# A change to a kernel

A Trainium2 kernel in Tile for eight cores. Each change is traced through the code before it is run; then its result is given, and at the end why.

## The inputs

From the reference program:

~~~python
D_MODEL = 1024
BATCH = 1
SEQ = 1024
DEPTH = 2
ALPHA = (2 * DEPTH) ** 0.25
BETA = (8 * DEPTH) ** -0.25
N_EVEN = (DEPTH + 1) // 2
N_ODD = DEPTH // 2
CHUNK = 128
A_WIDTH = D_MODEL // 2
A_GROUPS = 4
A_GROUP_DIM = A_WIDTH // A_GROUPS
B_HEADS = 8
B_KV_HEADS = 2
B_HEAD_DIM = (D_MODEL // 2) // B_HEADS
CMP_STRIDE = 16
CMP_BLOCK = 2 * CMP_STRIDE
SEL_BLOCK = 64
N_SELECT = 16
WINDOW = 512
Q_BLOCK = 128
N_BUCKETS = 32
MAX_DISTANCE = 1024
CONV_WIDTH = 31
FFN_HIDDEN = ((8 * D_MODEL // 3 + 255) // 256) * 256
PROJ_WIDTH = 2 * A_WIDTH + B_HEADS * B_HEAD_DIM + 6 * B_KV_HEADS * B_HEAD_DIM + 3 * B_HEADS
NEG_INF = -1e30
FORCE = 1e9
kernel_name = "hybrid_gmlp_nsa_conformer_deepnorm"
~~~

The reference program's inputs, by name, type and shape, before any split over the cores:

~~~text
x: bfloat16 [1, 1024, 1024]
rel_bias: bfloat16 [32, 8]
hyb_w_in: bfloat16 [1, 1024, 2328]
hyb_w_out: bfloat16 [1, 1024, 1024]
gmlp_ln_g: bfloat16 [1, 512]
gmlp_ln_b: bfloat16 [1, 512]
gmlp_w_s: bfloat16 [1, 4, 128, 128]
gmlp_b_s: bfloat16 [1, 4, 128]
cmp_pe_k: bfloat16 [1, 32, 64]
cmp_w1_k: bfloat16 [1, 2048, 64]
cmp_w2_k: bfloat16 [1, 64, 64]
cmp_pe_v: bfloat16 [1, 32, 64]
cmp_w1_v: bfloat16 [1, 2048, 64]
cmp_w2_v: bfloat16 [1, 64, 64]
conv_w_in: bfloat16 [1, 1024, 2048]
conv_b_in: bfloat16 [1, 2048]
conv_dw_w: bfloat16 [1, 31, 1024]
conv_dw_b: bfloat16 [1, 1024]
conv_ln_g: bfloat16 [1, 1024]
conv_ln_b: bfloat16 [1, 1024]
conv_w_out: bfloat16 [1, 1024, 1024]
conv_b_out: bfloat16 [1, 1024]
ffn_w_gate: bfloat16 [2, 1024, 2816]
ffn_w_up: bfloat16 [2, 1024, 2816]
ffn_w_down: bfloat16 [2, 2816, 1024]
norm_mix_g: bfloat16 [2, 1024]
norm_mix_b: bfloat16 [2, 1024]
norm_ffn_g: bfloat16 [2, 1024]
norm_ffn_b: bfloat16 [2, 1024]
~~~

## The kernel

This version passes the check below. Lines that stand in the diff are not repeated here, as marked.

~~~python
import numpy as np
import ml_dtypes
import concourse.bass as bass
import concourse.tile as tile
from concourse import mybir
from concourse.masks import make_identity
AF = mybir.ActivationFunctionType
ALU = mybir.AluOpType
AX = mybir.AxisListType
BF = mybir.dt.bfloat16
F32 = mybir.dt.float32
P = 128
D = 1024
T = 1024
HID = 2816
ALPHA = 4 ** 0.25
EPS = 1e-5
MASK = -1e30
FLOOR = -1e29
BUCKET_START = [0, 1, 2, 3, 4, 5, 6, 7, 8, 9, 10, 11, 12, 13, 14, 15, 16, 21, 27, 35, 46, 59, 77, 99,
                128, 166, 216, 280, 363, 470, 609, 790]
WIN = 512
L_S = 1151
L_W = 767
L_C = 2016
OFF_G, OFF_W, OFF_C = 0, L_S, L_S + L_W
L_ALL = 8 * 512
def input_shard_spec():
    return {"rel_bias": (None, ("core_a", "core_b", "hbm"))}
def _one_hot():
    starts = np.array(BUCKET_START)
    oh = np.zeros((33, L_ALL), np.float32)
    def put(off, dists, limit=None):
        for n, d in enumerate(dists):
            if d < 0 or (limit is not None and d >= limit):
                oh[32, off + n] = 1.0
            else:
                oh[np.searchsorted(starts, d, side="right") - 1, off + n] = 1.0
    put(OFF_G, 1023 - np.arange(L_S))
    put(OFF_W, 639 - np.arange(L_W), WIN)
    put(OFF_C, 992 - np.arange(L_C))
    return oh.astype(ml_dtypes.bfloat16)
def kernel(tc, ins, outs):
    nc = tc.nc
    groups = [list(range(8))]
    pid = nc.partition_id()
    order = tc.manual_schedule(engines={mybir.EngineType.SP})
    order.__enter__()
    x = ins["x"][0]
    w_in = ins["hyb_w_in"][0]
    oh_dram = nc.inline_tensor(_one_hot(), name="bucket_onehot")
    gtab = nc.dram_tensor("gtab", [8, 512], BF)
    const = tc.alloc_tile_pool(name="const", bufs=1)
    ring = tc.alloc_tile_pool(name="ring", bufs=9)
    work = tc.alloc_tile_pool(name="work", bufs=2)
    psA = tc.alloc_tile_pool(name="psA", bufs=4, space=bass.MemoryType.PSUM)
    psT = tc.alloc_tile_pool(name="psT", bufs=2, space=bass.MemoryType.PSUM)
    after_dep = mybir.DependencyInfo(mybir.DependencyClass.NoSync, mybir.DependencyReason.SCHED_ONLY)
    sync_dep = mybir.DependencyInfo(mybir.DependencyClass.Sync, mybir.DependencyReason.DATA)
    w_dmas, hold = [], []
    def wtile(src, kt, n, depth=3):
        t = ring.tile([P, kt, n], BF, name="wt", tag="wt")
        d = nc.sync.dma_start(t[:], src)
        for h in hold:
            tc.add_manual_dep(d.ins, h.name, sync_dep, reason="leave the queues to the exchange")
        hold.clear()
        if len(w_dmas) >= depth:
            tc.add_manual_dep(d.ins, w_dmas[-depth].ins.name, sync_dep, reason="bounded prefetch depth")
        w_dmas.append(d)
        return t
    ident = const.tile([P, P], BF, name="ident")
    make_identity(nc, ident[:])
    ident_a = const.tile([P, P], BF, name="ident_a")
    nc.vector.tensor_scalar(ident_a[:], ident[:], ALPHA, None, ALU.mult)
    flip = const.tile([P, P], BF, name="flip")
    nc.gpsimd.memset(flip[:], 0.0)
    nc.gpsimd.affine_select(out=flip[:], in_=flip[:], pattern=[[1, P]], compare_op=ALU.not_equal, fill=1.0, base=-127,
                            channel_multiplier=1)
    ones = const.tile([P, P], BF, name="ones")
# ... lines 80 to 91 stand in the diff
    xo = att.tile([P, D], BF, name="xo")
    nc.sync.dma_start(xo[:], x[bass.ds(pid * P, P), :])
    w_qkv = [wtile(w_in_k[:, :, lo:lo + n], 8, n) for lo, n in ((1024, 512), (1536, 512))]
    early = tc.alloc_tile_pool(name="early", bufs=1)
    oh = early.tile([33, L_ALL], BF, name="oh")
    nc.sync.dma_start(oh[:], oh_dram[:, :])
    tbl = att.tile([33, 1], BF, name="tbl")
    nc.vector.memset(tbl[32:33, :], MASK)
    nc.sync.dma_start(tbl[0:32, :], ins["rel_bias"][:, :])
    w_qkv.append(wtile(w_in_k[:, :, 2048:2328], 8, 280))
    def cols(name, layer, lo, n):
# ... lines 103 to 113 stand in the diff
    send = att.tile([P, 8, BLK], BF, name="send")
    rcv = att.tile([P, 8, BLK], BF, name="rcv")
    nc.gpsimd.memset(send[:, :, V_S + 64:V_S + 65], 1.0)
    nc.gpsimd.memset(send[:, :, V_W + 64:BLK], 1.0)
    for c, n in ((0, 512), (1, 512), (2, 280)):
        ps = psA.tile([P, 512], F32, name="psa", tag="a")
        for k in range(8):
            nc.tensor.matmul(ps[:, 0:n], xoT[:, k, :], w_qkv[c][:, k, :], start=(k == 0), stop=(k == 7))
        if c == 0:
            nc.vector.tensor_scalar(send[:, :, Q_:Q_ + 64], ps[:].rearrange("p (s d) -> p s d", s=8), 0.125, None, ALU.mult)
        else:
            for q, off in enumerate((K_C, V_C, K_S, V_S) if c == 1 else (K_W, V_W)):
                dst = send[:, :, off:off + 64].rearrange("p (g s) d -> p g s d", g=2)
                src = ps[:, q * P:(q + 1) * P].rearrange("p (g d) -> p g d", g=2).unsqueeze(2).broadcast_to([P, 2, 4, 64])
                if q % 2:
                    nc.vector.tensor_copy(dst, src)
                else:
                    nc.scalar.copy(dst, src)
        if c == 2:
            nc.vector.tensor_copy(send[:, :, G_:G_ + 3], ps[:, 256:280].rearrange("p (s d) -> p s d", s=8))
    for b in range(2):
        ps = psA.tile([P, 512], F32, name="psa", tag="a")
        for r in range(4):
            c = b * 4 + r
            nc.tensor.matmul(ps[32 * r:32 * r + 32, :], tbl[:].broadcast_to([33, 32]), oh[:, c * 512:(c + 1) * 512], start=True,
                             stop=True, tile_position=(0, 32 * r))
        gs = work.tile([P, 512], BF, name="gs")
        nc.scalar.copy(gs[:], ps[:])
        nc.sync.dma_start(gtab[b * 4:b * 4 + 4, :], gs[0:P:32, :])
    gflat = gtab[:, :].flatten()
    def toeplitz(off, parts, step, n):
        a = gflat[off:off + n].unsqueeze(0).broadcast_to([parts, n])
        v = [list(p) for p in a.ap]
        v[0] = [step, parts]
        return bass.AP(tensor=a.tensor, offset=a.offset, ap=v)
    tab_s = att.tile([P, T], BF, name="tab_s")
    tab_w = att.tile([P, 640], BF, name="tab_w")
    tab_c = att.tile([63, T], BF, name="tab_c")
    nc.sync.dma_start(tab_s[:], toeplitz(OFF_G, P, 1, T))
    nc.sync.dma_start(tab_w[:], toeplitz(OFF_W, P, 1, 640))
    nc.sync.dma_start(tab_c[:], toeplitz(OFF_C, 63, 16, T))
    with tc.collective(replica_groups=groups, shared_outs=[rcv[:]], sems=1) as cc:
        (recv,) = cc.sems
        inc = cc.remote_dma_broadcast_einops(rcv[:], send[:], remote_sem=recv, rearrange="R p S f -> S p R f")
        cc.wait_inc(recv, inc, acquire=[rcv[:]])
    k_T = att.tile([P, T], BF, name="k_T")
    kv_c = att.tile([P, T + 32], BF, name="kv_c")
    q_s = att.tile([P, T], BF, name="q_s")
    q_w = att.tile([P, T], BF, name="q_w")
    nc.gpsimd.memset(q_s[64:128, :], 0.0)
    nc.gpsimd.memset(q_w[0:64, :], 0.0)
    pt = psT.tile([P, 8, P], BF, name="pst", tag="t")
    for i in range(8):
        t_ = nc.tensor.transpose(pt[0:64, i, :], rcv[:, i, Q_:Q_ + 64], flip[:], tile_position=(0, 0))
        nc.tensor.transpose(pt[64:128, i, :], rcv[:, i, Q_:Q_ + 64], flip[:], tile_position=(0, 64))
    hold.append(t_.ins)
    nc.vector.tensor_copy(q_s[0:64, :], pt[0:64].rearrange("p a b -> p (a b)"))
    nc.scalar.copy(q_w[64:128, :], pt[64:128].rearrange("p a b -> p (a b)"))
    pt = psT.tile([P, 8, P], BF, name="pst", tag="t")
    for i in range(8):
        nc.tensor.transpose(pt[:, i, :], rcv[:, i, K_S:K_S + P], ident[:])
    nc.vector.tensor_copy(k_T[:, 0:512], pt[:, 0:4].rearrange("p a b -> p (a b)"))
    nc.scalar.copy(k_T[:, 512:1024], pt[:, 4:8].rearrange("p a b -> p (a b)"))
    pt = psT.tile([P, 8, P], BF, name="pst", tag="t")
    for i in range(8):
        nc.tensor.transpose(pt[:, i, :], rcv[:, i, K_C:K_C + P], ident[:])
    nc.scalar.copy(kv_c[:, 0:T], pt[:].rearrange("p a b -> p (a b)"))
    gate = att.tile([P, 8, 3], F32, name="gate")
    nc.scalar.activation(gate[:], rcv[:, :, G_:G_ + 3], AF.Tanh, scale=0.5)
    nc.vector.tensor_scalar(gate[:], gate[:], 0.5, 0.5, ALU.mult, ALU.add)
    w1 = att.tile([P, 32, 64], BF, name="w1")
# ... lines 185 to 259 stand in the diff
    BR = {"s": (0, q_s, tab_s, V_S), "w": (1, q_w, tab_w, V_W)}
    def extent(i, nm):
        lo = 0 if nm == "s" else max(0, i - 4)
        return lo, i + 1 - lo
    def softmax_row(i):
        out = {}
        for nm, (b, qq, tab, _) in BR.items():
            j0, n = extent(i, nm)
            z = prob.tile([P, 8 if nm == "s" else 5, P], F32, name=f"z{nm}", tag=f"z{nm}")
            zf = z[:].rearrange("p a b -> p (a b)")
            off = (7 - i) * P if nm == "s" else (5 - n) * P
            for lo in range(0, n * P, 512):
                w = min(512, n * P - lo)
                ps = psA.tile([P, 512], F32, name="psa", tag="a")
                nc.tensor.matmul(ps[:, 0:w], qq[:, i * P:(i + 1) * P], k_T[:, j0 * P + lo:j0 * P + lo + w], start=True, stop=True)
                nc.vector.tensor_tensor_reduce(zf[:, lo:lo + w], ps[:, 0:w], tab[:, off + lo:off + lo + w], 1.0,
                                               m_all[:, i, b:b + 1] if lo else FLOOR, ALU.add, ALU.max, m_all[:, i, b:b + 1])
            out[nm] = zf, n
        nc.vector.tensor_scalar(negm[:, i, :], m_all[:, i, :], -1.0, None, ALU.mult)
        pr = {}
        for nm, (zf, n) in out.items():
            pq = prob.tile([P, 8 if nm == "s" else 5, P], BF, name=f"p{nm}", tag=f"p{nm}")
            nc.scalar.activation(pq[:].rearrange("p a b -> p (a b)")[:, 0:n * P], zf[:, 0:n * P], AF.Exp,
                                 bias=negm[:, i, BR[nm][0]:BR[nm][0] + 1])
            pr[nm] = pq
        return pr
    def weigh_row(i, pr, po):
        nc.tensor.matmul(po[:, i % 2, 0, :], pcT[:, i, :], v_c[:], start=True, stop=True)
        for nm, (b, _, _, vo) in BR.items():
            j0, n = extent(i, nm)
# ... lines 290 to 296 stand in the diff
    def outputs(i0, po):
        den = work.tile([P, 2, 3], F32, name="den")
        nc.vector.tensor_scalar(den[:], po[:, :, :, 64], 1e-30, None, ALU.max)
        nc.vector.reciprocal(den[:], den[:])
        nc.vector.tensor_tensor(den[:], den[:], gate[:, i0:i0 + 2, :], ALU.mult)
        br = work.tile([P, 2, 3, 64], F32, name="br")
# ... lines 303 to 310 stand in the diff
        nc.tensor.matmul(ps[:, i, 0:63], tab_c[:, (7 - i) * P:(8 - i) * P], ident[0:63, 0:63], start=False, stop=True)
    nc.vector.tensor_reduce(m_c[:], ps[:, :, 0:63], AX.X, ALU.max)
    nc.vector.tensor_scalar(m_c[:], m_c[:], FLOOR, -1.0, ALU.max, ALU.mult)
    zc = att.tile([P, 8, 63], F32, name="zcmp")
    nc.vector.tensor_tensor(zc[:], ps[:, :, 0:63], m_c[:].unsqueeze(2).broadcast_to([P, 8, 63]), ALU.add)
    pc = att.tile([P, 8, 64], BF, name="pc")
    nc.scalar.activation(pc[:, :, 0:63], zc[:], AF.Exp)
    pt = psT.tile([P, 8, P], BF, name="pst", tag="t")
    for i in range(8):
        nc.tensor.transpose(pt[0:63, i, :], pc[:, i, 0:63], flip[:])
    pcT = att.tile([63, 8, P], BF, name="pcT")
    nc.scalar.copy(pcT[:], pt[0:63])
    po = None
    for i in range(7, -1, -1):
# ... lines 325 to 391 stand in the diff
    def ln_T(y, g_row, b_row, func=None):
# ... lines 393 to 426 stand in the diff
            pg = psA.tile([P, 512], F32, name="psa", tag="a")
            pu = psA.tile([P, 512], F32, name="psa", tag="a")
            for ps, w in ((pg, wg), (pu, wu)):
                for q in range(kts):
                    for k in range(8):
                        nc.tensor.matmul(ps[:, q * P:(q + 1) * P], w[:, k, q * P:(q + 1) * P], xt[:, k, :], start=(k == 0),
                                         stop=(k == 7))
            if c == 0:
                residual(y, xt)
            sg = lat.tile([P, 512], F32, name="sg", tag="sg", bufs=2)
            nc.scalar.activation(sg[:, 0:n], pg[:, 0:n], AF.Silu)
            hT = lat.tile([P, 4, P], BF, name="hT", tag="hT", bufs=2)
            hi = nc.vector.tensor_tensor(hT[:, 0:kts, :], sg[:, 0:n].rearrange("p (q t) -> p q t", t=P),
                                         pu[:, 0:n].rearrange("p (q t) -> p q t", t=P), ALU.mult)
            if side:
                side(c, hi)
            if pend:
                down(*pend)
            pend = (c, hT, wd, kts)
        down(*pend)
    y = new_y()
    residual(y, xoT)
# ... lines 449 to 455 stand in the diff
    dve_diag = [(ct, tp) for ct in (2, 3, 4) for tp in range(31)]
    pool_diag = [(ct, tp) for ct in (5, 6, 7) for tp in range(0, 31, 4)]
    def make_diag(c, hi):
        for ct, tp in dve_diag[16 * c:16 * c + 16]:
            d = nc.vector.tensor_scalar(diag[ct][:, tp, :], ident[:], dwT[:, tp, ct:ct + 1], None, ALU.mult)
            tc.add_manual_dep(d.ins, hi.ins.name, after_dep, reason="beside the feed-forward")
        if c == 0:
            for ct, tp in pool_diag:
                n = min(4, 31 - tp)
                d = nc.gpsimd.tensor_tensor(diag[ct][:, tp:tp + n, :], ident[:].unsqueeze(1).broadcast_to([P, n, P]),
                                            dwT[:, tp:tp + n, ct:ct + 1].broadcast_to([P, n, P]), ALU.mult)
                tc.add_manual_dep(d.ins, hi.ins.name, sync_dep, reason="after the first norm")
    y = new_y()
    ffn(x1, 0, y, make_diag)
    x2 = ln_T(y, "norm_ffn_g0", "norm_ffn_b0")
# ... lines 471 to 478 stand in the diff
        pg = psA.tile([P, 4, P], F32, name="psa", tag="a")
# ... lines 480 to 486 stand in the diff
        nc.scalar.activation(th[:], pg[:], AF.Tanh, scale=0.5)
        nc.vector.scalar_tensor_tensor(hp[:, c4, 32:160], th[:], 1.0, pa[:], ALU.add, ALU.mult)
        hsend = cv.tile([P, 4, 30], BF, name=f"hsend{c}")
        nc.vector.tensor_copy(hsend[:], hp[:, c4, 130:160])
        halo = cv.tile([P, 9, 4, 30], BF, name=f"halo{c}")
        nc.gpsimd.memset(halo[:, 0], 0.0)
        hflat = halo[:].rearrange("p r k t -> p r (k t)")[:, 1:9, :]
        with tc.collective(replica_groups=groups, shared_outs=[hflat], sems=1) as cc:
            (recv,) = cc.sems
# ... lines 496 to 526 stand in the diff
    gbf = fin.tile([P, 2, D], BF, name="gbf")
    y = new_y()
    ffn(x3, 1, y)
    for j, nm in enumerate(("norm_ffn_g", "norm_ffn_b")):
        nc.sync.dma_start(gbf[:, j, :], ins[nm][1:2, :].broadcast_to([P, D]))
    mv, rs = ln_stats(y)
    zf = fin.tile([P, D], F32, name="zf")
    mine = fin.tile([P, D], BF, name="mine")
# ... lines 535 to 541 stand in the diff
        inc = cc.remote_dma_broadcast_einops(every[:], mine[:], remote_sem=recv, repeat="R p f -> S p R f")
        cc.wait_inc(recv, inc, acquire=[every[:]])
    nc.sync.dma_start(outs[0][0].rearrange("(r p) f -> p r f", p=P), every[:])
    order.__exit__(None, None, None)
    for pl in (fin, lat, psY, psT, psA, work, ring, const):
        pl.release()
~~~

## The check

Each version is built for the chip and then run in the instruction-level simulator with its race detector on. The run must end, and the outputs must be finite and agree with the reference within bounds. A version can fail by a data race, a semaphore race, a deadlock, NaN or inf, wrong values, a read of memory that it has not written, or a refusal by the build. The simulator fills memory that was never written with NaN and refuses most reads of bytes that still belong to an earlier tile. Tile gives a tile its slot at its first write; tiles of one tag take their slots in the order in which the code first writes them, while other ready work may be reordered; a deadlock over slots is found when the kernel is built.

## Change 1, to the kernel above

~~~diff
--- before.py
+++ after.py
@@ -80,12 +80,8 @@
     nc.vector.memset(ones[:], 1.0)
     identf = const.tile([P, P], F32, name="identf")
     nc.vector.tensor_copy(identf[:], ident[:])
-    mhalf = const.tile([P, 1], F32, name="mhalf")
-    nc.gpsimd.memset(mhalf[:], -0.5)
     def rsqrt_to(out, var):
-        tmp = work.tile([P, 1], F32, name="rs_tmp")
-        nc.vector.tensor_scalar(tmp[:], var, EPS, None, ALU.add)
-        nc.gpsimd.tensor_tensor(out, tmp[:], mhalf[:], ALU.pow)
+        nc.vector.tensor_scalar(out, var, EPS, -0.5, ALU.add, ALU.pow)
     att = tc.alloc_tile_pool(name="att", bufs=1)
     psS = tc.alloc_tile_pool(name="psS", bufs=2, space=bass.MemoryType.PSUM)
     w_in_k = w_in.rearrange("(k p) n -> p k n", p=P)
@@ -103,11 +99,41 @@
         return ins[name][layer].rearrange("(k p) n -> p k n", p=P)[:, :, lo:lo + n]
     w_uv = [None, None]
     w_uv[1] = wtile(w_in_k[:, :, 512:1024], 8, 512)
+    w2 = att.tile([P, 64], BF, name="w2")
+    nc.gpsimd.dma_start(w2[0:64, :], ins["cmp_w2_k"][0])
+    nc.gpsimd.dma_start(w2[64:128, :], ins["cmp_w2_v"][0])
+    pe = att.tile([32, 2, 64], BF, name="pe")
+    nc.gpsimd.dma_start(pe[:, 0, :], ins["cmp_pe_k"][0])
+    nc.gpsimd.dma_start(pe[:, 1, :], ins["cmp_pe_v"][0])
+    gln = att.tile([P, 2, 512], BF, name="gln")
+    nc.gpsimd.dma_start(gln[:, 0, :], ins["gmlp_ln_g"][0:1, :].broadcast_to([P, 512]))
+    nc.gpsimd.dma_start(gln[:, 1, :], ins["gmlp_ln_b"][0:1, :].broadcast_to([P, 512]))
+    wsn = att.tile([P, 4, P], BF, name="wsn")
+    nc.gpsimd.dma_start(wsn[:], ins["gmlp_w_s"][0].rearrange("g t s -> t g s"))
+    prm = const.tile([72, P], BF, name="prm")
+    rows = {}
+    n_rows = 0
+    for nm, ap in [("gmlp_b_s", ins["gmlp_b_s"][0])] + [
+            (f"{nm}{layer}", ins[nm][layer].rearrange("(k p) -> k p", p=P))
+            for nm, layer in (("norm_mix_g", 0), ("norm_mix_b", 0), ("norm_ffn_g", 0), ("norm_ffn_b", 0), ("conv_ln_g", 0),
+                              ("conv_ln_b", 0), ("norm_mix_g", 1), ("norm_mix_b", 1))]:
+        rows[nm] = n_rows
+        nc.gpsimd.dma_start(prm[n_rows:n_rows + ap.shape[0], :], ap)
+        n_rows += ap.shape[0]
+    dwr = [const.tile([124, P], BF, name=f"dwr{i}") for i in range(2)]
+    dw_rows = ins["conv_dw_w"][0].rearrange("t (k p) -> (t k) p", p=P)
+    for i in range(2):
+        nc.gpsimd.dma_start(dwr[i][:], dw_rows[i * 124:(i + 1) * 124, :])
+    brow = const.tile([P, 4 * D], BF, name="brow")
+    nc.gpsimd.memset(brow[:], 0.0)
+    for j, (nm, n) in enumerate((("conv_b_in", 2 * D), ("conv_b_out", D), ("conv_dw_b", D))):
+        o = (0, 2 * D, 3 * D)[j]
+        nc.gpsimd.dma_start(brow[0:1, o:o + n], ins[nm][:, :])
     def transpose_into(dst, src, n):
         pt = psT.tile([P, 8, P], BF, name="pst", tag="t")
         for k in range(n):
             nc.tensor.transpose(pt[:, k, :], src[:, k * P:(k + 1) * P], ident[:])
-        nc.vector.tensor_copy(dst, pt[:, 0:n, :])
+        return nc.vector.tensor_copy(dst, pt[:, 0:n, :])
     xoT = const.tile([P, 8, P], BF, name="xoT")
     transpose_into(xoT[:], xo, 8)
     K_S, K_W, K_C, V_C, Q_, V_S, V_W, G_, BLK = 0, 64, 128, 192, 256, 320, 385, 450, 456
@@ -185,75 +211,35 @@
     w1_d = nc.sync.dma_start(w1[0:64], ins["cmp_w1_k"][0].rearrange("(l d) o -> d l o", d=64))
     tc.add_manual_dep(w1_d.ins, hold.pop().name, sync_dep, reason="leave the queues to the exchange")
     nc.sync.dma_start(w1[64:128], ins["cmp_w1_v"][0].rearrange("(l d) o -> d l o", d=64))
-    w2 = att.tile([P, 64], BF, name="w2")
-    nc.sync.dma_start(w2[0:64, :], ins["cmp_w2_k"][0])
-    nc.sync.dma_start(w2[64:128, :], ins["cmp_w2_v"][0])
-    pe = att.tile([32, 2, 64], BF, name="pe")
-    nc.sync.dma_start(pe[:, 0, :], ins["cmp_pe_k"][0])
-    nc.sync.dma_start(pe[:, 1, :], ins["cmp_pe_v"][0])
     w_uv[0] = wtile(w_in_k[:, :, 0:512], 8, 512)
-    gln = att.tile([P, 2, 512], BF, name="gln")
-    nc.sync.dma_start(gln[:, 0, :], ins["gmlp_ln_g"][0:1, :].broadcast_to([P, 512]))
-    nc.sync.dma_start(gln[:, 1, :], ins["gmlp_ln_b"][0:1, :].broadcast_to([P, 512]))
-    wsn = att.tile([P, 4, P], BF, name="wsn")
-    nc.sync.dma_start(wsn[:], ins["gmlp_w_s"][0].rearrange("g t s -> t g s"))
-    prm = const.tile([72, P], BF, name="prm")
-    rows = {}
-    n_rows = 0
-    for nm, ap in [("gmlp_b_s", ins["gmlp_b_s"][0])] + [
-            (f"{nm}{layer}", ins[nm][layer].rearrange("(k p) -> k p", p=P))
-            for nm, layer in (("norm_mix_g", 0), ("norm_mix_b", 0), ("norm_ffn_g", 0), ("norm_ffn_b", 0), ("conv_ln_g", 0),
-                              ("conv_ln_b", 0), ("norm_mix_g", 1), ("norm_mix_b", 1))]:
-        rows[nm] = n_rows
-        nc.sync.dma_start(prm[n_rows:n_rows + ap.shape[0], :], ap)
-        n_rows += ap.shape[0]
-    dwr = [const.tile([124, P], BF, name=f"dwr{i}") for i in range(2)]
-    dw_rows = ins["conv_dw_w"][0].rearrange("t (k p) -> (t k) p", p=P)
-    for i in range(2):
-        nc.sync.dma_start(dwr[i][:], dw_rows[i * 124:(i + 1) * 124, :])
     w_o = [wtile(cols("hyb_w_out", 0, c * 512, 512), 8, 512) for c in range(2)]
-    brow = const.tile([1, 4 * D], BF, name="brow")
-    nc.sync.dma_start(brow[:, 0:2 * D], ins["conv_b_in"][:, :])
-    nc.sync.dma_start(brow[:, 2 * D:3 * D], ins["conv_b_out"][:, :])
-    nc.sync.dma_start(brow[:, 3 * D:4 * D], ins["conv_dw_b"][:, :])
     chunks = [(c * 512, min(512, HID - c * 512)) for c in range(6)]
     prmT = const.tile([P, 72], F32, name="prmT")
     dwT = const.tile([P, 31, 8], F32, name="dwT")
     wsT = att.tile([P, 4, P], BF, name="wsT")
+    def gelu(out, src, shape, nm, bias=None):
+        hz = work.tile(shape, F32, name=f"hz_{shape[1]}")
+        t = work.tile(shape, F32, name=f"gt_{shape[1]}")
+        if bias is None:
+            nc.scalar.mul(hz[:], src, 0.5)
+        else:
+            nc.vector.tensor_scalar(hz[:], src, bias, 0.5, ALU.add, ALU.mult)
+        nc.gpsimd.tensor_tensor(t[:], hz[:], hz[:], ALU.mult)
+        nc.gpsimd.tensor_scalar(t[:], t[:], 4 * 0.044715, 1.0, ALU.mult, ALU.add)
+        nc.gpsimd.tensor_tensor(t[:], t[:], hz[:], ALU.mult)
+        nc.scalar.activation(t[:], t[:], AF.Tanh, scale=2 * 0.7978845608028654)
+        nc.gpsimd.scalar_tensor_tensor(out, t[:], 1.0, hz[:], ALU.add, ALU.mult)
     uv = [None, None]
     def project_uv(c):
         ps = psA.tile([P, 512], F32, name="psa", tag="a")
         for k in range(8):
             nc.tensor.matmul(ps[:], xoT[:, k, :], w_uv[c][:, k, :], start=(k == 0), stop=(k == 7))
         uv[c] = att.tile([P, 512], F32, name=f"uv{c}")
-        nc.scalar.activation(uv[c][:], ps[:], AF.Gelu_apprx_tanh)
+        gelu(uv[c][:], ps[:], [P, 512], f"uv{c}")
     project_uv(1)
-    pt = psT.tile([P, 8, P], BF, name="pst", tag="t")
-    nc.tensor.transpose(pt[:, 0, 0:32], pe[:].rearrange("p a b -> p (a b)"), ident[0:32, 0:32])
-    nc.vector.tensor_copy(kv_c[:, T:T + 32], pt[:, 0, 0:32])
-    ps = psA.tile([P, 512], F32, name="psa", tag="a")
-    for l in range(32):
-        for half in range(2):
-            pr = slice(64 * half, 64 * half + 64)
-            nc.tensor.matmul(ps[pr, 0:65], w1[pr, l, :], kv_c[pr, l:l + 1025:16], start=(l == 0), stop=(l == 31),
-                             tile_position=(64 * half, 64 * half))
-    cb = att.tile([P, 1], F32, name="cb")
-    nc.vector.tensor_copy(cb[:], ps[:, 64:65])
-    h1 = att.tile([P, 63], BF, name="h1")
-    nc.scalar.activation(h1[:], ps[:, 0:63], AF.Gelu_apprx_tanh, bias=cb[:])
-    kcT = att.tile([P, 63], BF, name="kcT")
-    v_c = att.tile([63, 65], BF, name="v_c")
-    nc.gpsimd.memset(kcT[64:128, :], 0.0)
-    nc.gpsimd.memset(v_c[:, 64:65], 1.0)
-    ps = psA.tile([P, 512], F32, name="psa", tag="a")
-    nc.tensor.matmul(ps[0:64, 0:63], w2[0:64, :], h1[0:64, :], start=True, stop=True)
-    nc.vector.tensor_copy(kcT[0:64, :], ps[0:64, 0:63])
-    ps = psA.tile([P, 512], F32, name="psa", tag="a")
-    nc.tensor.matmul(ps[0:63, 0:64], h1[64:128, :], w2[64:128, :], start=True, stop=True)
-    nc.vector.tensor_copy(v_c[:, 0:64], ps[0:63, 0:64])
     o_all = const.tile([P, 8, 64], BF, name="o_all")
     early.release()
-    prob = tc.alloc_tile_pool(name="prob", bufs=2)
+    prob = tc.alloc_tile_pool(name="prob", bufs=3)
     m_all = att.tile([P, 8, 2], F32, name="m_all")
     negm = att.tile([P, 8, 2], F32, name="negm")
     m_c = att.tile([P, 8], F32, name="m_c")
@@ -290,7 +276,7 @@
             pt = psS.tile([P, 8, P], BF, name="ptp", tag="s")
             for j in range(n):
                 nc.tensor.transpose(pt[:, j, :], pr[nm][:, j, :], flip[:])
-            pT = prob.tile([P, 8 if nm == "s" else 5, P], BF, name=f"t{nm}", tag=f"t{nm}")
+            pT = prob.tile([P, 8 if nm == "s" else 5, P], BF, name=f"t{nm}", tag=f"t{nm}", bufs=2)
             (nc.scalar.copy if nm == "s" else nc.vector.tensor_copy)(pT[:, 0:n, :], pt[:, 0:n, :])
             for j in range(n):
                 nc.tensor.matmul(po[:, i % 2, 1 + b, :], pT[:, j, :], rcv[:, j0 + j, vo:vo + 65], start=(j == 0), stop=(j == n - 1))
@@ -303,8 +289,32 @@
         nc.vector.tensor_tensor(br[:], po[:, :, :, 0:64], den[:].unsqueeze(3).broadcast_to([P, 2, 3, 64]), ALU.mult)
         nc.gpsimd.tensor_tensor(br[:, :, 0, :], br[:, :, 0, :], br[:, :, 1, :], ALU.add)
         nc.gpsimd.tensor_tensor(o_all[:, i0:i0 + 2, :], br[:, :, 0, :], br[:, :, 2, :], ALU.add)
-    prs = {7: softmax_row(7)}
-    prs[6] = softmax_row(6)
+    prs = {i: softmax_row(i) for i in (7, 6)}
+    pt = psT.tile([P, 8, P], BF, name="pst", tag="t")
+    nc.tensor.transpose(pt[:, 0, 0:32], pe[:].rearrange("p a b -> p (a b)"), ident[0:32, 0:32])
+    nc.vector.tensor_copy(kv_c[:, T:T + 32], pt[:, 0, 0:32])
+    ps = psA.tile([P, 512], F32, name="psa", tag="a")
+    for l in range(32):
+        for half in range(2):
+            pr = slice(64 * half, 64 * half + 64)
+            nc.tensor.matmul(ps[pr, 0:65], w1[pr, l, :], kv_c[pr, l:l + 1025:16], start=(l == 0), stop=(l == 31),
+                             tile_position=(64 * half, 64 * half))
+    cb = att.tile([P, 1], F32, name="cb")
+    nc.vector.tensor_copy(cb[:], ps[:, 64:65])
+    h1 = att.tile([P, 63], BF, name="h1")
+    gelu(h1[:], ps[:, 0:63], [P, 63], "h1", cb[:])
+    kcT = att.tile([P, 63], BF, name="kcT")
+    v_c = att.tile([63, 65], BF, name="v_c")
+    nc.gpsimd.memset(kcT[64:128, :], 0.0)
+    nc.gpsimd.memset(v_c[:, 64:65], 1.0)
+    ps = psA.tile([P, 512], F32, name="psa", tag="a")
+    nc.tensor.matmul(ps[0:64, 0:63], w2[0:64, :], h1[0:64, :], start=True, stop=True)
+    nc.vector.tensor_copy(kcT[0:64, :], ps[0:64, 0:63])
+    ps = psA.tile([P, 512], F32, name="psa", tag="a")
+    nc.tensor.matmul(ps[0:63, 0:64], h1[64:128, :], w2[64:128, :], start=True, stop=True)
+    nc.vector.tensor_copy(v_c[:, 0:64], ps[0:63, 0:64])
+    prs[5] = softmax_row(5)
+    project_uv(0)
     ps = psA.tile([P, 8, 64], F32, name="psa", tag="a")
     for i in range(8):
         nc.tensor.matmul(ps[:, i, 0:63], q_s[:, i * P:(i + 1) * P], kcT[:], start=True, stop=False)
@@ -325,67 +335,67 @@
         if i % 2:
             po = psT.tile([P, 2, 3, 65], F32, name="po", tag="t")
         weigh_row(i, prs.pop(i), po)
-        if i >= 2:
-            prs[i - 2] = softmax_row(i - 2)
+        if i >= 3:
+            prs[i - 3] = softmax_row(i - 3)
         if i % 2 == 0:
             outputs(i, po)
-    project_uv(0)
-    pt = psT.tile([P, 8, P], BF, name="pst", tag="t")
-    nc.tensor.transpose(pt[:, 0, 0:n_rows], prm[0:n_rows, :], ident[0:n_rows, 0:n_rows])
-    nc.vector.tensor_copy(prmT[:, 0:n_rows], pt[:, 0, 0:n_rows])
-    pt = psT.tile([P, 8, P], BF, name="pst", tag="t")
-    for g in range(4):
-        nc.tensor.transpose(pt[:, g, :], wsn[:, g, :], ident[:])
-    nc.vector.tensor_copy(wsT[:], pt[:, 0:4, :])
-    nc.gpsimd.affine_select(out=wsT[:], in_=wsT[:], pattern=[[0, 4], [1, P]], compare_op=ALU.is_ge, fill=0.0, base=0,
-                            channel_multiplier=-1)
-    st = work.tile([P, 6], F32, name="st1")
-    mv = work.tile([P, 2], F32, name="mv")
-    rs = work.tile([P, 1], F32, name="rs")
-    nc.vector.bn_stats(st[:], uv[1][:])
-    nc.vector.bn_aggr(mv[:], st[:])
-    rsqrt_to(rs[:], mv[:, 1:2])
-    vf = att.tile([P, 512], F32, name="vf")
-    vz = att.tile([P, 512], BF, name="vz")
-    nc.vector.scalar_tensor_tensor(vf[:], uv[1][:], mv[:, 0:1], gln[:, 0, :], ALU.subtract, ALU.mult)
-    nc.vector.scalar_tensor_tensor(vz[:], vf[:], rs[:], gln[:, 1, :], ALU.mult, ALU.add)
-    ps = psA.tile([P, 512], F32, name="psa", tag="a")
-    for g in range(4):
-        nc.tensor.matmul(ps[:, g * P:(g + 1) * P], wsT[:, g, :], vz[:, g * P:(g + 1) * P], start=True, stop=True)
-    cat = att.tile([P, 512], BF, name="cat")
-    r0 = rows["gmlp_b_s"]
-    for g in range(4):
-        gs_ = slice(g * P, (g + 1) * P)
-        nc.vector.scalar_tensor_tensor(cat[:, gs_], ps[:, gs_], prmT[:, r0 + g:r0 + g + 1], uv[0][:, gs_], ALU.add, ALU.mult)
-    catT = const.tile([P, 8, P], BF, name="catT")
-    transpose_into(catT[:, 0:4, :], cat, 4)
-    pt = psT.tile([P, 8, P], BF, name="pst", tag="t")
-    for i in range(2):
-        nc.tensor.transpose(pt[:, i, 0:124], dwr[i][:], ident[0:124, 0:124])
-        nc.vector.tensor_scalar(dwT[:].rearrange("p t k -> p (t k)")[:, i * 124:(i + 1) * 124], pt[:, i, 0:124], 0.5, None,
-                                ALU.mult)
+        if i == 5:
+            pt = psT.tile([P, 8, P], BF, name="pst", tag="t")
+            nc.tensor.transpose(pt[:, 0, 0:n_rows], prm[0:n_rows, :], ident[0:n_rows, 0:n_rows])
+            nc.vector.tensor_copy(prmT[:, 0:n_rows], pt[:, 0, 0:n_rows])
+            pt = psT.tile([P, 8, P], BF, name="pst", tag="t")
+            for g in range(4):
+                nc.tensor.transpose(pt[:, g, :], wsn[:, g, :], ident[:])
+            nc.vector.tensor_copy(wsT[:], pt[:, 0:4, :])
+            nc.gpsimd.affine_select(out=wsT[:], in_=wsT[:], pattern=[[0, 4], [1, P]], compare_op=ALU.is_ge, fill=0.0, base=0,
+                                    channel_multiplier=-1)
+            pt = psT.tile([P, 8, P], BF, name="pst", tag="t")
+            for i in range(2):
+                nc.tensor.transpose(pt[:, i, 0:124], dwr[i][:], ident[0:124, 0:124])
+                nc.vector.tensor_scalar(dwT[:].rearrange("p t k -> p (t k)")[:, i * 124:(i + 1) * 124], pt[:, i, 0:124], 0.5, None,
+                                        ALU.mult)
+            st = work.tile([P, 6], F32, name="st1")
+            mv = work.tile([P, 2], F32, name="mv")
+            rs = work.tile([P, 1], F32, name="rs")
+            nc.vector.bn_stats(st[:], uv[1][:])
+            nc.vector.bn_aggr(mv[:], st[:])
+            rsqrt_to(rs[:], mv[:, 1:2])
+            vf = att.tile([P, 512], F32, name="vf")
+            vz = att.tile([P, 512], BF, name="vz")
+            nc.gpsimd.scalar_tensor_tensor(vf[:], uv[1][:], mv[:, 0:1], gln[:, 0, :], ALU.subtract, ALU.mult)
+            nc.gpsimd.scalar_tensor_tensor(vz[:], vf[:], rs[:], gln[:, 1, :], ALU.mult, ALU.add)
+            ps = psA.tile([P, 512], F32, name="psa", tag="a")
+            for g in range(4):
+                nc.tensor.matmul(ps[:, g * P:(g + 1) * P], wsT[:, g, :], vz[:, g * P:(g + 1) * P], start=True, stop=True)
+            cat = att.tile([P, 512], BF, name="cat")
+            r0 = rows["gmlp_b_s"]
+            for g in range(4):
+                gs_ = slice(g * P, (g + 1) * P)
+                nc.vector.scalar_tensor_tensor(cat[:, gs_], ps[:, gs_], prmT[:, r0 + g:r0 + g + 1], uv[0][:, gs_], ALU.add, ALU.mult)
+            catT = const.tile([P, 8, P], BF, name="catT")
+            transpose_into(catT[:, 0:4, :], cat, 4)
     b_all = const.tile([P, 8, 64], BF, name="b_all")
     with tc.collective(replica_groups=groups, shared_outs=[b_all[:]], sems=1) as cc:
         (recv,) = cc.sems
         inc = cc.remote_dma_broadcast_einops(b_all[:], o_all[:], remote_sem=recv, rearrange="R p S f -> S p R f")
         cc.wait_inc(recv, inc, acquire=[b_all[:]])
-    transpose_into(catT[:, 4:8, :], b_all[:].rearrange("p h d -> p (h d)"), 4)
+    arrived = transpose_into(catT[:, 4:8, :], b_all[:].rearrange("p h d -> p (h d)"), 4)
     prob.release()
     psS.release()
     att.release()
     psY = tc.alloc_tile_pool(name="psY", bufs=1, space=bass.MemoryType.PSUM)
     lat = tc.alloc_tile_pool(name="lat", bufs=1)
     def new_y():
-        return psY.tile([P, D], F32, name="y", tag="y")
+        return [psY.tile([P, 512], F32, name=f"y{h}", tag=f"y{h}") for h in range(2)]
     def residual(y, xTt):
         for k in range(8):
-            nc.tensor.matmul(y[:, k * P:(k + 1) * P], xTt[:, k, :], ident_a[:], start=(k % 4 == 0), stop=False)
+            nc.tensor.matmul(y[k // 4][:, k % 4 * P:k % 4 * P + P], xTt[:, k, :], ident_a[:], start=(k % 4 == 0), stop=False)
     def ln_stats(y):
         st = work.tile([P, 2, 6], F32, name="st2")
         mv = work.tile([P, 2], F32, name="mv")
         rs = work.tile([P, 1], F32, name="rs")
         for h in range(2):
-            nc.vector.bn_stats(st[:, h, :], y[:, h * 512:(h + 1) * 512])
+            nc.vector.bn_stats(st[:, h, :], y[h][:])
         nc.vector.bn_aggr(mv[:], st[:])
         rsqrt_to(rs[:], mv[:, 1:2])
         return mv, rs
@@ -393,34 +403,40 @@
         mv, rs = ln_stats(y)
         nmr = work.tile([P, 1], F32, name="nmr")
         nc.vector.scalar_tensor_tensor(nmr[:], mv[:, 0:1], -1.0, rs[:], ALU.mult, ALU.mult)
-        xn = lat.tile([P, D], F32, name="xn", tag="xn")
+        xn = [lat.tile([P, 512], F32, name=f"xn{h}", tag=f"xn{h}") for h in range(2)]
         xt = lat.tile([P, 8, P], BF, name="xt", tag="xt", bufs=2)
-        nc.vector.tensor_scalar(xn[:, 0:512], y[:, 0:512], mv[:, 0:1], rs[:], ALU.subtract, ALU.mult)
-        nc.scalar.activation(xn[:, 512:1024], y[:, 512:1024], AF.Identity, bias=nmr[:], scale=rs[:])
+        nc.vector.tensor_scalar(xn[0][:], y[0][:], mv[:, 0:1], rs[:], ALU.subtract, ALU.mult)
+        nc.scalar.activation(xn[1][:], y[1][:], AF.Identity, bias=nmr[:], scale=rs[:])
         g0, b0 = rows[g_row], rows[b_row]
         for h in range(2):
             pt = psT.tile([P, 4, P], F32, name="ptf", tag="t")
             for k in range(4):
-                nc.tensor.transpose(pt[:, k, :], xn[:, (4 * h + k) * P:(4 * h + k + 1) * P], identf[:])
+                nc.tensor.transpose(pt[:, k, :], xn[h][:, k * P:(k + 1) * P], identf[:])
             for k in range(4 * h, 4 * h + 4):
                 g, b = prmT[:, g0 + k:g0 + k + 1], prmT[:, b0 + k:b0 + k + 1]
-                if func is not None:
+                if func is not None and h == 0:
                     nc.scalar.activation(xt[:, k, :], pt[:, k % 4, :], func, bias=b, scale=g)
-                elif k < 6:
+                elif func is not None:
+                    nc.vector.tensor_scalar(xn[0][:, k % 4 * P:k % 4 * P + P], pt[:, k % 4, :], g, b, ALU.mult, ALU.add)
+                elif k % 2 == 0:
                     nc.vector.tensor_scalar(xt[:, k, :], pt[:, k % 4, :], g, b, ALU.mult, ALU.add)
                 else:
                     nc.scalar.activation(xt[:, k, :], pt[:, k % 4, :], AF.Identity, bias=b, scale=g)
+            if func is not None and h == 1:
+                nc.scalar.activation(xt[:, 4:8, :], xn[0][:].rearrange("p (k t) -> p k t", t=P), func)
         return xt
     def ffn(xt, layer, y, side=None):
         wd_src = ins["ffn_w_down"][layer].rearrange("(k p) n -> p k n", p=P)
         def down(c, hT, wd, kts):
             last = c == len(chunks) - 1
             for h, q in [(h, q) for h in range(2) for q in range(kts)] if last else [(h, q) for q in range(kts) for h in range(2)]:
-                nc.tensor.matmul(y[:, h * 512:(h + 1) * 512], hT[:, q, :], wd[:, q, h * 512:(h + 1) * 512],
+                nc.tensor.matmul(y[h][:], hT[:, q, :], wd[:, q, h * 512:(h + 1) * 512],
                                  start=False, stop=(last and q == kts - 1))
         pend = None
         for c, (lo, n) in enumerate(chunks):
             kts = n // P
+            if c == 1 and layer == 0:
+                hold.append(arrived.ins)
             wg = wtile(cols("ffn_w_gate", layer, lo, n), 8, n)
             wu = wtile(cols("ffn_w_up", layer, lo, n), 8, n)
             wd = wtile(wd_src[:, c * 4:c * 4 + kts, :], kts, D)
@@ -449,7 +465,7 @@
     for k0 in (0, 4):
         for h in range(2):
             for k in range(k0, k0 + 4):
-                nc.tensor.matmul(y[:, h * 512:(h + 1) * 512], catT[:, k, :], w_o[h][:, k, :], start=False, stop=(k == 7))
+                nc.tensor.matmul(y[h][:], catT[:, k, :], w_o[h][:, k, :], start=False, stop=(k == 7))
     x1 = ln_T(y, "norm_mix_g0", "norm_mix_b0")
     cv = tc.alloc_tile_pool(name="cv", bufs=1)
     diag = {ct: cv.tile([P, 31, P], BF, name=f"dg{ct}") for ct in range(2, 8)}
@@ -471,8 +487,8 @@
     w_ci = [wtile(cols("conv_w_in", 0, c * 512, 512), 8, 512) for c in (2, 0, 3, 1)]
     w_co = [wtile(cols("conv_w_out", 0, c * 512, 512), 8, 512) for c in range(2)]
     hp = cv.tile([P, 8, 160], BF, name="hp")
-    acc = cv.tile([P, 2, P], F32, name="acc")
-    accb = cv.tile([P, 2, P], BF, name="accb")
+    acc = [cv.tile([P, P], F32, name=f"acc{n}") for n in range(3)]
+    accb = [cv.tile([P, P], BF, name=f"accb{n}") for n in range(3)]
     yc = new_y()
     for c in range(2):
         c4 = slice(4 * c, 4 * c + 4)
@@ -480,7 +496,7 @@
         pa = psA.tile([P, 4, P], F32, name="psa", tag="a")
         for ps, w, off in ((pg, w_ci[2 * c], 1024 + c * 512), (pa, w_ci[2 * c + 1], c * 512)):
             for q in range(4):
-                nc.tensor.matmul(ps[:, q, :], brow[:, off + q * P:off + q * P + P], ones[0:1, :], start=True, stop=False)
+                nc.tensor.matmul(ps[:, q, :], brow[:, off + q * P:off + q * P + P], ones[:], start=True, stop=False)
                 for k in range(8):
                     nc.tensor.matmul(ps[:, q, :], w[:, k, q * P:(q + 1) * P], x2[:, k, :], start=False, stop=(k == 7))
         th = lat.tile([P, 4, P], F32, name="th", tag="sg", bufs=2)
@@ -496,31 +512,34 @@
             inc = cc.remote_dma_broadcast_einops(hflat, hsend[:].rearrange("p k t -> p (k t)"), remote_sem=recv,
                                                  repeat="R p f -> S p R f")
             cc.wait_inc(recv, inc, acquire=[hflat])
-        hc = nc.vector.tensor_copy(hp[:, c4, 2:32], halo[:, bass.ds(pid, 1), :, :].rearrange("p o k t -> p (o k) t"))
+        hc = nc.gpsimd.tensor_copy(hp[:, c4, 2:32], halo[:, bass.ds(pid, 1), :, :].rearrange("p o k t -> p (o k) t"))
     hold.append(hc.ins)
-    for ct in range(2):
-        nc.vector.tensor_scalar(acc[:, ct, :], hp[:, ct, 2:130], dwT[:, 0, ct:ct + 1], None, ALU.mult)
-        for tp in range(1, 31):
-            nc.vector.scalar_tensor_tensor(acc[:, ct, :] if tp < 30 else accb[:, ct, :], hp[:, ct, 2 + tp:130 + tp],
-                                           dwT[:, tp, ct:ct + 1], acc[:, ct, :], ALU.mult, ALU.add)
+    shares = [(nc.vector, 0, range(0, 31)), (nc.gpsimd, 1, range(0, 17)), (nc.vector, 1, range(17, 31))]
+    for n, (eng, ct, taps) in enumerate(shares):
+        for tp in taps:
+            h_, w_ = hp[:, ct, 2 + tp:130 + tp], dwT[:, tp, ct:ct + 1]
+            if tp == taps[0]:
+                eng.tensor_scalar(acc[n][:], h_, w_, None, ALU.mult)
+            else:
+                eng.scalar_tensor_tensor((accb if tp == taps[-1] else acc)[n][:], h_, w_, acc[n][:], ALU.mult, ALU.add)
     for h in range(2):
-        nc.tensor.matmul(yc[:, h * 512:(h + 1) * 512], ones[0:1, :], brow[:, 3 * D + h * 512:3 * D + h * 512 + 512], start=True,
+        nc.tensor.matmul(yc[h][:], ones[:], brow[:, 3 * D + h * 512:3 * D + h * 512 + 512], start=True,
                          stop=False)
     for ct in (2, 3, 4, 5, 6, 7):
         for tp in range(31):
-            nc.tensor.matmul(yc[:, ct * P:(ct + 1) * P], hp[:, ct, 2 + tp:130 + tp], diag[ct][:, tp, :], start=False,
+            nc.tensor.matmul(yc[ct // 4][:, ct % 4 * P:ct % 4 * P + P], hp[:, ct, 2 + tp:130 + tp], diag[ct][:, tp, :], start=False,
                              stop=(ct == 7 and tp == 30))
-    for ct in range(2):
-        nc.tensor.matmul(yc[:, ct * P:(ct + 1) * P], accb[:, ct, :], ident[:], start=False, stop=(ct == 1))
+    for n, (_, ct, _) in enumerate(shares):
+        nc.tensor.matmul(yc[0][:, ct * P:(ct + 1) * P], accb[n][:], ident[:], start=False, stop=(n == 2))
     sT = ln_T(yc, "conv_ln_g0", "conv_ln_b0", AF.Silu)
     y = new_y()
     residual(y, x2)
     for h in range(2):
-        nc.tensor.matmul(y[:, h * 512:(h + 1) * 512], ones[0:1, :], brow[:, 2 * D + h * 512:2 * D + h * 512 + 512], start=False,
+        nc.tensor.matmul(y[h][:], ones[:], brow[:, 2 * D + h * 512:2 * D + h * 512 + 512], start=False,
                          stop=False)
     for h in range(2):
         for k in range(8):
-            nc.tensor.matmul(y[:, h * 512:(h + 1) * 512], sT[:, k, :], w_co[h][:, k, :], start=False, stop=(k == 7))
+            nc.tensor.matmul(y[h][:], sT[:, k, :], w_co[h][:, k, :], start=False, stop=(k == 7))
     x3 = ln_T(y, "norm_mix_g1", "norm_mix_b1")
     cv.release()
     fin = tc.alloc_tile_pool(name="fin", bufs=1)
@@ -535,7 +554,7 @@
     every = fin.tile([P, 8, D], BF, name="every")
     for h in range(2):
         hs = slice(h * 512, h * 512 + 512)
-        nc.vector.scalar_tensor_tensor(zf[:, hs], y[:, hs], mv[:, 0:1], gbf[:, 0, hs], ALU.subtract, ALU.mult)
+        nc.vector.scalar_tensor_tensor(zf[:, hs], y[h][:], mv[:, 0:1], gbf[:, 0, hs], ALU.subtract, ALU.mult)
         nc.vector.scalar_tensor_tensor(mine[:, hs], zf[:, hs], rs[:], gbf[:, 1, hs], ALU.mult, ALU.add)
     with tc.collective(replica_groups=groups, shared_outs=[every[:]], sems=1) as cc:
         (recv,) = cc.sems
~~~

### Trace

1. Hunks in order.
 - `rsqrt_to` becomes one VectorE `tensor_scalar` (add, pow); `mhalf` and `rs_tmp` go.
 - Parameter loads (`w2`, `pe`, `gln`, `wsn`, `prm`, `dwr`, `brow`) move earlier and from `nc.sync` to `nc.gpsimd`. `brow` grows from 1 to 128 partitions with a memset. `transpose_into` returns its copy.
 - Gelu is composed by hand (`work` tiles `hz_*`, `gt_*`). The compression block moves after `softmax_row(7)` and `softmax_row(6)`. `prob` takes bufs=3, with `t{nm}` kept at 2.
 - Row softmax runs three ahead; `project_uv(0)` moves up; the gMLP block moves inside the row loop at `i == 5`.
 - `arrived` is put in `hold` at `c == 1`, layer 0.
 - `y` and `xn` become pairs of 512-column tiles; `ln_T` changes its engine split.
 - Bias matmuls contract over 128 rows. The halo copy goes to Pool. Convolution taps are split into three shares with `acc[n]`, `accb[n]`.

2. `nc.vector.tensor_scalar(out, var, EPS, -0.5, ALU.add, ALU.pow)`. It computes (var+eps)^-0.5, with fp32 immediates, an fp32 SBUF input and an fp32 [P,1] output. Variance is nonnegative and EPS positive, so there is no NaN. `mhalf` had no other printed reader. The Trainium skill does not list pow per engine; nothing printed refuses it.

3. Does each moved load precede its readers under the same name? `w2`, `pe`, `gln`, `wsn`, `prm`, `dwr` are written before the first matmul and read much later. `prm` gets 4 + 8·8 = 68 rows, and only `prm[0:n_rows, :]` is read. No dtype changes, and the Pool queue carries plain copies. `hold.pop()` for `w1_d` still finds `t_.ins`, because no `wtile` call lies between the append and the pop.

4. `brow`: `nc.gpsimd.memset(brow[:], 0.0)` and then DMAs into `brow[0:1, o:o + n]`, with o = 0, 2048, 3072 and n = 2048, 1024, 1024, covering row 0. Tile tracks the write after write. With `ones[:]` of [128,128], the sum over p of brow[p,m]·1 equals brow[0,m]. In the other direction, `ones[:]` stationary and `brow[:, ...512]` moving gives the bias on all 128 output rows. Both agree with the old one-row form, and rows 1 to 127 are zero rather than unwritten.

5. Gelu: hz = x/2; t = hz²; t·0.17886+1 = 1+0.044715x²; times hz; tanh with scale 1.59577 gives tanh(0.79788(x+0.044715x³)); (t+1)·hz = 0.5x(1+tanh). That is the same function. Does Pool touch PSUM? `src` is PSUM, but it is read only by `nc.scalar.mul` or `nc.vector.tensor_scalar`; Pool sees `hz`, `t` and `uv` or `h1`, all SBUF. The skill's rule that GpSimd has no PSUM port holds. With a bias, (x+cb)·0.5 is right, and `ps[:, 0:63]` has all 128 partitions written by the two halves.

6. Moved compression block: `kcT`, `v_c`, `h1`, `cb` are now written after two `softmax_row` calls. Those read `q_s`, `q_w`, `k_T`, tables, `m_all` and `negm`, and none of these four. The first `kcT` reader is the `ps[:, i, 0:63]` loop, after `project_uv(0)`; `v_c` is first read in `weigh_row(7)`. Both follow. `pr` at kernel level is a slice, while `softmax_row` has its own local `pr`, so neither overwrites the other.

7. Row pipeline. `prs` starts as {7,6}, then 5. i=7 pops 7 and makes 4; i=6 makes 3; i=5 makes 2; i=4 makes 1; i=3 makes 0; i=2, 1, 0 pop the rest. At most three rows are live, and `prob` has three slots each for `zs`, `zw`, `ps`, `pw`. Row 4's `ps` and `pw` tiles need row 7's slots, freed by `weigh_row(7)`, and its `zs` and `zw` tiles need those freed by row 7's Exp; both precede them. No cycle.

8. PSUM tag "t" has two slots, and at `i == 5` a `po` is live (rows 5 and 4). Four `pt` tiles come next: prm, wsn, dwr and the `cat` transpose. Can they starve? `po` keeps one slot and the four take the other in turn, each freed by its VectorE copy. None of the four waits for `po`. Even if a `pt` were assigned `po`'s slot, `weigh_row(4)` and `outputs(4)` need no new "t" tile and could run ahead. Their `psS` and `t{nm}` tiles depend on rows already softmaxed. No deadlock is forced.

9. `for i in range(2):` inside `if i == 5:` leaves i at 1. It stands after `outputs` in the body, the remaining lines use g, and the outer loop reassigns i to 4. The rebinding is harmless. `uv[0]` exists since `project_uv(0)`; `uv[1]` is earlier still.

10. `vf` and `vz` on Pool: operands are `uv[1]`, `mv`, `gln`, `vf`, `rs`, all SBUF. Pointer scalars are fp32. The reads stay on the partitions each core wrote, and Tile places the waits from VectorE. The Trainium skill does not say whether Pool takes `scalar_tensor_tensor`; this remains the main build question, shared by `gelu` and the convolution.

11. `hold.append(arrived.ins)` at c=1, layer 0: the next `wtile` is chunk 1's `wg`, whose SP DMA waits for the `catT[:, 4:8]` copy. That copy needs the exchange of `o_all`, which comes from rows using `w_qkv`, `w1`, `w2`: all SP loads earlier than this one. SP runs in program order and nothing before `arrived` needs a later SP load. The ring has issued w_qkv×3, uv×2, w_o×2, then wg, wu, wd for chunk 0; the tenth load reuses the first `w_qkv` slot, long read. No cycle.

12. Split `y`: tags y0 and y1 with bufs=1 take 2 banks, beside psA 4 and psT 2: eight. `residual` sends k=0..3 to y[0] and 4..7 to y[1], with start at k=0 and k=4, so each bank's bits are cleared once and later columns overwrite and then accumulate. Printed uses are all rewritten: `y[h][:]` in `down`, in the mix, in the conv output, in `ln_stats` and in the final loop. `yc` gets start=True per half before any diag matmul; stop falls on ct=7, tp=30 for yc[1] and on n==2 for yc[0].

13. `ln_T` with Silu: for h=1, VectorE writes `xn[0]` after the h=0 transposes read it. Is the overwrite ordered? It is the same tile, so Tile's write-after-read tracking makes it wait for TensorE. k=4..7 land in columns 0..511 with their own g and b; then one Silu writes `xt[:, 4:8, :]`. Values match the old form. Without func, even k goes to VectorE and odd k to ScalarE in one PSUM bank; the bank rule is the skill's collision warning, and Tile serializes a same-bank pair of two engines within one tile.

14. Convolution shares: n=0 is ct 0, taps 0..30; n=1 is ct 1, taps 0..16 on Pool; n=2 is ct 1, taps 17..30. First taps write `acc[n]`, last taps `accb[n]`; n=2 starts at 17 with `tensor_scalar`, so nothing unwritten is read. Tap 30 reads hp 32:160 and tap 0 reads 2:130; columns 0 and 1 are never read. The three matmuls add `accb[n]` to columns 0, 128, 128 of yc[0]: 31 taps for both ct.

15. Halo copy on Pool: source and destination are SBUF, and `pid` indexes 0..7 of nine slots, slot 0 being zeroed. `acquire=[hflat]` covers the received slots. Pool waiting for exchange 0 before exchange 1 closes no cross-core loop, since each core sends exchange 0 before its copy.

16. Space: `prob` is 3·(4096+2560+2048+1280) + 2·(2048+1280) = 36608 bytes, from 26624. With ring 73728, att about 53000, const about 18000 and work about 14500, the total is near 196000, against about 212992 usable. It fits by more than 5 KiB.

17. Weighing: no order, slot or value fault was found. The riskiest new access is the rewrite of `xn[0]` in `ln_T`, closed by Tile's tracking of the transposes on that tile. The remaining doubt is Pool legality of `scalar_tensor_tensor`, which would be a build refusal. A pass is forecast.

Verdict before the run: it passes the check (chance of passing: 77 in 100).

### Result

The version was refused by the build.

~~~text
ValueError: I-343: Engine Pool is invalid for TensorScalarPtr instruction. Must be DVE. A scalar_tensor_tensor runs only on the Vector engine (DVE), and the compiler refuses the program. Use nc.vector.scalar_tensor_tensor
~~~

## Trying a fix

Step 10 left this open: I-343 refuses a Pool TensorScalarPtr from `scalar_tensor_tensor`. Change 1 puts it in `gelu`, `vf`, `vz` and share `n=1`. The first three go to VectorE as the message says; the share stays on Pool through `tensor_tensor` products and sums, its first tap's pointer scalar included.

~~~diff
--- before.py
+++ after.py
@@ -229,5 +229,5 @@
         nc.gpsimd.tensor_tensor(t[:], t[:], hz[:], ALU.mult)
         nc.scalar.activation(t[:], t[:], AF.Tanh, scale=2 * 0.7978845608028654)
-        nc.gpsimd.scalar_tensor_tensor(out, t[:], 1.0, hz[:], ALU.add, ALU.mult)
+        nc.vector.scalar_tensor_tensor(out, t[:], 1.0, hz[:], ALU.add, ALU.mult)
     uv = [None, None]
     def project_uv(c):
@@ -363,6 +363,6 @@
             vf = att.tile([P, 512], F32, name="vf")
             vz = att.tile([P, 512], BF, name="vz")
-            nc.gpsimd.scalar_tensor_tensor(vf[:], uv[1][:], mv[:, 0:1], gln[:, 0, :], ALU.subtract, ALU.mult)
-            nc.gpsimd.scalar_tensor_tensor(vz[:], vf[:], rs[:], gln[:, 1, :], ALU.mult, ALU.add)
+            nc.vector.scalar_tensor_tensor(vf[:], uv[1][:], mv[:, 0:1], gln[:, 0, :], ALU.subtract, ALU.mult)
+            nc.vector.scalar_tensor_tensor(vz[:], vf[:], rs[:], gln[:, 1, :], ALU.mult, ALU.add)
             ps = psA.tile([P, 512], F32, name="psa", tag="a")
             for g in range(4):
@@ -490,4 +490,5 @@
     acc = [cv.tile([P, P], F32, name=f"acc{n}") for n in range(3)]
     accb = [cv.tile([P, P], BF, name=f"accb{n}") for n in range(3)]
+    prod = cv.tile([P, P], F32, name="prod")
     yc = new_y()
     for c in range(2):
@@ -519,5 +520,10 @@
         for tp in taps:
             h_, w_ = hp[:, ct, 2 + tp:130 + tp], dwT[:, tp, ct:ct + 1]
-            if tp == taps[0]:
+            if n == 1:
+                dst = acc[n] if tp == taps[0] else prod
+                eng.tensor_tensor(dst[:], h_, w_.broadcast_to([P, P]), ALU.mult)
+                if tp != taps[0]:
+                    eng.tensor_tensor((accb if tp == taps[-1] else acc)[n][:], acc[n][:], prod[:], ALU.add)
+            elif tp == taps[0]:
                 eng.tensor_scalar(acc[n][:], h_, w_, None, ALU.mult)
             else:
~~~

No printed `scalar_tensor_tensor` is left on Pool. Its share forms the same 17 products and 16 sums through `tensor_tensor`, whose bf16 by broadcast fp32 form `make_diag` already uses. `prod` adds 512 bytes per partition, within step 16's margin. The remaining risks are `tensor_scalar` with immediates on Pool in `gelu`, `pow` on VectorE, and a later fault that the build had not reached. Chance of passing: 77 in 100.

The patched version stopped with an error in the simulator.

~~~text
concourse.bass_interp.WorkerFailure: Worker process crashed during simulation: 1 (exit code 1), 2 (exit code 1), 5 (exit code 1), 7 (exit code 1), 8 (exit code 1)
Worker 1 raised NotImplementedError: DVE TensorScalarPtr wait:S[DVE_88]>=13 out=[dt.float32@rs_715_set:[[1, 128], [1, 1]]] in=[dt.float32@mv_714_set+1:[[2, 128], [1, 1]], 0.00001, -0.5] op0=AluOpType.add reverse0=False op1=AluOpType.pow reverse1=False apply_transpose=False is_tensor_scalar_addr=False is_scalar_tensor_tensor=False is_tensor_tensor_scan=False negate_second_output=False  update:S[DVE_88]++1 layer=timed_kernel: pow has no VectorE implementation on trn2 (neuron-cc rejects it); use GpSimd
(The other workers' errors are in this exception's `raised`, and on stderr.)
~~~

### A second try, on top of the first

The first fault is gone: the build accepts the program, and another fault that it hid now shows. Worker 1's message names a DVE TensorScalarPtr from `mv` column 1 into `rs`, with 0.00001, -0.5, add and pow. That is `nc.vector.tensor_scalar(out, var, EPS, -0.5, ALU.add, ALU.pow)`, which change 1 put in `rsqrt_to`; pow has no VectorE implementation on trn2. Step 2 checked its values and left the engine open. The repair can supply the power on Pool. The kernel before the change did so with an add on VectorE into `rs_tmp`, then a Pool `tensor_tensor` against `mhalf`, and passed. Mending the helper serves both printed callers, the gMLP block and `ln_stats`. No other printed line uses `ALU.pow`.

~~~diff
--- before.py
+++ after.py
@@ -81,6 +81,10 @@
     identf = const.tile([P, P], F32, name="identf")
     nc.vector.tensor_copy(identf[:], ident[:])
+    mhalf = const.tile([P, 1], F32, name="mhalf")
+    nc.gpsimd.memset(mhalf[:], -0.5)
     def rsqrt_to(out, var):
-        nc.vector.tensor_scalar(out, var, EPS, -0.5, ALU.add, ALU.pow)
+        tmp = work.tile([P, 1], F32, name="rs_tmp")
+        nc.vector.tensor_scalar(tmp[:], var, EPS, None, ALU.add)
+        nc.gpsimd.tensor_tensor(out, tmp[:], mhalf[:], ALU.pow)
     att = tc.alloc_tile_pool(name="att", bufs=1)
     psS = tc.alloc_tile_pool(name="psS", bufs=2, space=bass.MemoryType.PSUM)
~~~

These lines passed in the kernel before the change. `mhalf` and two `rs_tmp` slots add little space, and Tile places the waits between VectorE and Pool. `uv[1]` feeds the first `bn_stats`, so the composed gelu had already run if the named `mv` is the gMLP block's or a later one. The later parts, the halo copy on Pool and the split convolution, have not been shown to run; a fault there is the main risk. Chance of passing: 84 in 100.

The patched version passed the check.

The run confirms both rules: no `scalar_tensor_tensor` on Pool and no `pow` on VectorE. It was not run on a chip. The patch cures both faults. It gives up the one-instruction `rsqrt_to` and the Pool place of `vf`, `vz` and `gelu`'s last step. No run tested whether share `n=1` needed `tensor_tensor` on its first tap. "within step 16's margin" is misapplied: `att` and `prob` are released before `cv` holds `prod`.

## Why change 1 failed

Which engine may run an instruction depends on its form as well as on the memory of its operands. The build's message gives the first rule: `scalar_tensor_tensor` belongs to VectorE alone. The kernel before the change kept to it in its printed lines by calling the form only through `nc.vector`.

The simulator's message gives the second rule: `pow` has no VectorE implementation on trn2, and neuron-cc rejects it. The build had stopped at the first fault, so this one showed only once that was gone. The kernel before the change was protected by its split: VectorE added `EPS`, and a Pool `tensor_tensor` took the power against `mhalf`.

On a chip. The build refuses this version, so no program exists and nothing reaches a chip.

The trace in hindsight. Step 10 called the engine of `scalar_tensor_tensor` the main build question, but settled only other points, such as that the operands are in SBUF. Step 17 forecast a pass with that question open, and the forecast was false. It was also wrong to call that question the remaining doubt, since `pow` on VectorE was a second one. Beside the arithmetic, step 5 tested only PSUM access for `gelu`. Step 14 placed a share on Pool and counted its taps, but did not test whether Pool takes the form that `eng` calls. Step 2 checked the arithmetic of the power and took it as legal on VectorE, which the second message refutes.

The printed code gave a sign, not a proof. In the kernel before the change the printed Pool compute calls are `memset`, `affine_select` and `tensor_tensor`, every printed `scalar_tensor_tensor` is on `nc.vector`, and the one printed `ALU.pow` is on Pool, behind an add kept on VectorE.

Step 8 gives the deciding fact first, that `po` holds one of two slots and each `pt` frees the other; its fallback on reordering is not needed. Step 11 is wrong to count `w2` among the SP loads, since the change moves it to `nc.gpsimd`; its conclusion does not depend on that, because a Pool-queue load waits for no later SP load. Step 16 counts `prob`, 36608 bytes, and `ring`, 73728 bytes, correctly; the terms that it marks with "about" are estimates.

To carry over. When a change moves an instruction between VectorE and Pool, check that its form and its operation are allowed on the new engine, not only its operands' memory. `scalar_tensor_tensor` is VectorE only, including where the engine arrives through a variable such as `eng`, and `pow` has no VectorE implementation on trn2. A refusal by the build can hide the second fault until the first is mended.
